# Semaphore waits of the Vector engine around the shared PSUM bank in the gate/up units of the feed-forward layer

A Trainium2 kernel in raw Bass, reviewed for correctness before it was run.

## The reference

~~~python
import math
import jax, jax.numpy as jnp
from jax import lax
import numpy as np
D_MODEL = 1024
BATCH = 1
SEQ = 256
DEPTH = 1
DEC_BATCH = 1
DEC_SEQ = 1024
PAST_LEN = 256
GRID_W = 64
EPS = 1e-6
D_HY = 512
HY_SHORT = 3
N_BANDS = 8
FILT_EMB = 1 + 2 * N_BANDS
FILT_HID = 64
DECAY_SLOW = -math.log(1e-2) / 1.5
DECAY_FAST = -math.log(1e-2) / 0.3
D_FN = 512
N_FN_GROUPS = 4
FN_GROUP = D_FN // N_FN_GROUPS
D_RG = 1024
N_RG_BLOCKS = 8
RG_BLOCK = D_RG // N_RG_BLOCKS
RG_CONV = 4
RG_C = 8.0
D_FF = -(-8 * D_MODEL // (3 * 256)) * 256
D_IN = 3 * D_HY + D_FN + 2 * D_RG + 3 * D_MODEL
SPLITS = (3 * D_HY, 3 * D_HY + D_FN, 3 * D_HY + D_FN + D_RG, 3 * D_HY + D_FN + 2 * D_RG)
kernel_name = 'hybrid_hyena_fnet_rglru_prefix_step'
def rmsnorm(x, g):
    xf = x.astype(jnp.float32)
    y = xf * lax.rsqrt(jnp.mean(xf * xf, axis=-1, keepdims=True) + EPS)
    return (y * g.astype(jnp.float32)).astype(x.dtype)
def depthwise_conv(x, w, b, pad_l, pad_r):
    L = x.shape[1]
    xp = jnp.pad(x, ((0, 0), (pad_l, pad_r), (0, 0)))
    out = b
    for k in range(w.shape[0]):
        out = out + xp[:, k:k + L] * w[k]
    return out
def hyena_filters(L, fw1, fb1, fw2, fb2, fw3, ffreq):
    f32 = jnp.float32
    t = jnp.arange(L, dtype=f32) / L
    ang = 2.0 * math.pi * t[:, None] * jnp.arange(1, N_BANDS + 1, dtype=f32)
    feats = jnp.concatenate([t[:, None], jnp.sin(ang), jnp.cos(ang)], axis=-1)
    freq = ffreq.astype(f32)
    h = jnp.sin(freq * (feats @ fw1.astype(f32) + fb1.astype(f32)))
    h = jnp.sin(freq * (h @ fw2.astype(f32) + fb2.astype(f32)))
    h = (h @ fw3.astype(f32)).reshape(L, 2, 2, D_HY)
    deltas = jnp.linspace(DECAY_SLOW, DECAY_FAST, D_HY, dtype=f32)
    h = h * jnp.exp(-t[:, None] * deltas)[:, None, None, :]
    fwd = h[:, :, 0]
    bwd = h[1:, :, 1][::-1]
    k = jnp.concatenate([fwd, jnp.zeros((1, 2, D_HY), f32), bwd], axis=0)
    k = k * lax.rsqrt(jnp.sum(k * k, axis=0, keepdims=True) + EPS)
    return jnp.fft.rfft(k, axis=0)
def fft_conv(z, kf):
    L = z.shape[1]
    zf = jnp.fft.rfft(z, n=2 * L, axis=1)
    return jnp.fft.irfft(zf * kf, n=2 * L, axis=1)[:, :L]
def hyena_branch(u, conv_w, conv_b, kf, bias):
    u = depthwise_conv(u, conv_w, conv_b, HY_SHORT // 2, HY_SHORT - 1 - HY_SHORT // 2).astype(jnp.float32)
    v, x1, x2 = jnp.split(u, 3, axis=-1)
    bias = bias.astype(jnp.float32)
    z = x1 * (fft_conv(v, kf[:, 0]) + bias[0] * v)
    z = x2 * (fft_conv(z, kf[:, 1]) + bias[1] * z)
    return z
def fnet_branch(u):
    B, L, _ = u.shape
    g = u.astype(jnp.float32).reshape(B, L, N_FN_GROUPS, FN_GROUP)
    return jnp.real(jnp.fft.fft2(g, axes=(1, 3), norm='ortho')).reshape(B, L, D_FN)
def _lin_combine(e1, e2):
    a1, b1 = e1
    a2, b2 = e2
    return a1 * a2, a2 * b1 + b2
def rglru_scan(x, w_r, b_r, w_i, b_i, lam, h0, reverse, reset):
    f32 = jnp.float32
    B, L, _ = x.shape
    xb = x.reshape(B, L, N_RG_BLOCKS, RG_BLOCK)
    r = jax.nn.sigmoid(jnp.einsum('blnc,ncd->blnd', xb, w_r.astype(f32)).reshape(B, L, D_RG) + b_r.astype(f32))
    i = jax.nn.sigmoid(jnp.einsum('blnc,ncd->blnd', xb, w_i.astype(f32)).reshape(B, L, D_RG) + b_i.astype(f32))
    log_a = -RG_C * r * jax.nn.softplus(-lam.astype(f32))
    a = jnp.exp(log_a)
    mult = jnp.sqrt(-jnp.expm1(2.0 * log_a))
    if reset:
        mult = mult.at[:, L - 1 if reverse else 0].set(1.0)
    A, Bc = lax.associative_scan(_lin_combine, (a, mult * (i * x)), axis=1, reverse=reverse)
    h = Bc + A * h0[:, None, :]
    final = h[:, 0] if reverse else h[:, -1]
    return h, final
def trunk_layer(x, mod, rg_h0, reset, lp):
    (n1, n2, w_in, hcw, hcb, fw1, fb1, fw2, fb2, fw3, ffreq, hbias, w_a, w_b,
     rcw, rcb, wr, br, wi, bi, lam, w_c, w_o, w_gu, w_down) = lp
    dt = x.dtype
    L = x.shape[1]
    sh1, sc1, g1, sh2, sc2, g2 = jnp.split(mod[:, None, :].astype(dt), 6, axis=-1)
    h = rmsnorm(x, n1) * (1 + sc1) + sh1
    u = h @ w_in
    u_hy, u_fn, u_rx, u_ry, u_g = jnp.split(u, SPLITS, axis=-1)
    kf = hyena_filters(L, fw1, fb1, fw2, fb2, fw3, ffreq)
    y_a = hyena_branch(u_hy, hcw, hcb, kf, hbias).astype(dt) @ w_a
    y_b = fnet_branch(u_fn).astype(dt) @ w_b
    xr = depthwise_conv(u_rx, rcw, rcb, RG_CONV // 2, RG_CONV - 1 - RG_CONV // 2).astype(jnp.float32)
    h_f, s_f = rglru_scan(xr, wr[0], br[0], wi[0], bi[0], lam[0], rg_h0[:, 0], False, reset)
    h_b, s_b = rglru_scan(xr, wr[1], br[1], wi[1], bi[1], lam[1], rg_h0[:, 1], True, reset)
    y_c = ((h_f + h_b).astype(dt) * jax.nn.gelu(u_ry)) @ w_c
    ga, gb, gc = jnp.split(jax.nn.sigmoid(u_g), 3, axis=-1)
    x = x + g1 * ((ga * y_a + gb * y_b + gc * y_c) @ w_o)
    h = rmsnorm(x, n2) * (1 + sc2) + sh2
    gt, up = jnp.split(h @ w_gu, 2, axis=-1)
    x = x + g2 * ((jax.nn.silu(gt) * up) @ w_down)
    return x, jnp.stack([s_f, s_b], axis=1)
def setup_inputs(seed: int = 0) -> dict:
    key = jax.random.key(seed)
    ks = iter(jax.random.split(key, 48))
    def nrm(shape, scale):
        return jax.random.normal(next(ks), shape, jnp.float32) * scale
    D = D_MODEL
    lam_u = jax.random.uniform(next(ks), (DEPTH, 2, D_RG), jnp.float32, 0.9, 0.999)
    return {
        'x_prompt': nrm((BATCH, SEQ, D), 1.0),
        'x_sample': nrm((DEC_BATCH, DEC_SEQ, D), 1.0),
        'c': nrm((DEC_BATCH, D), 1.0),
        'state_rglru': nrm((DEC_BATCH, DEPTH, 2, D_RG), 0.5),
        'c_ctx': nrm((D,), 1.0),
        'norm1_g': 1.0 + nrm((DEPTH, D), 0.02),
        'norm2_g': 1.0 + nrm((DEPTH, D), 0.02),
        'w_ada': nrm((DEPTH, D, 6 * D), 0.5 * D ** -0.5),
        'b_ada': nrm((DEPTH, 6 * D), 0.01),
        'w_in': nrm((DEPTH, D, D_IN), D ** -0.5),
        'hy_conv_w': nrm((DEPTH, HY_SHORT, 3 * D_HY), HY_SHORT ** -0.5),
        'hy_conv_b': nrm((DEPTH, 3 * D_HY), 0.01),
        'hy_f_w1': nrm((DEPTH, FILT_EMB, FILT_HID), FILT_EMB ** -0.5),
        'hy_f_b1': nrm((DEPTH, FILT_HID), 0.1),
        'hy_f_w2': nrm((DEPTH, FILT_HID, FILT_HID), FILT_HID ** -0.5),
        'hy_f_b2': nrm((DEPTH, FILT_HID), 0.1),
        'hy_f_w3': nrm((DEPTH, FILT_HID, 4 * D_HY), FILT_HID ** -0.5),
        'hy_f_freq': 1.0 + nrm((DEPTH, FILT_HID), 0.1),
        'hy_bias': nrm((DEPTH, 2, D_HY), 0.1),
        'w_a': nrm((DEPTH, D_HY, D), D_HY ** -0.5),
        'w_b': nrm((DEPTH, D_FN, D), D_FN ** -0.5),
        'rg_conv_w': nrm((DEPTH, RG_CONV, D_RG), RG_CONV ** -0.5),
        'rg_conv_b': nrm((DEPTH, D_RG), 0.01),
        'rg_wr': nrm((DEPTH, 2, N_RG_BLOCKS, RG_BLOCK, RG_BLOCK), RG_BLOCK ** -0.5),
        'rg_br': nrm((DEPTH, 2, D_RG), 0.01),
        'rg_wi': nrm((DEPTH, 2, N_RG_BLOCKS, RG_BLOCK, RG_BLOCK), RG_BLOCK ** -0.5),
        'rg_bi': nrm((DEPTH, 2, D_RG), 0.01),
        'rg_lam': jnp.log(lam_u) - jnp.log1p(-lam_u),
        'w_c': nrm((DEPTH, D_RG, D), D_RG ** -0.5),
        'w_o': nrm((DEPTH, D, D), D ** -0.5),
        'w_gu': nrm((DEPTH, D, 2 * D_FF), D ** -0.5),
        'w_down': nrm((DEPTH, D_FF, D), D_FF ** -0.5),
        'final_g': 1.0 + nrm((D,), 0.02),
    }
def reference(x_prompt, x_sample, c, state_rglru, c_ctx, norm1_g, norm2_g, w_ada, b_ada, w_in,
              hy_conv_w, hy_conv_b, hy_f_w1, hy_f_b1, hy_f_w2, hy_f_b2, hy_f_w3, hy_f_freq, hy_bias,
              w_a, w_b, rg_conv_w, rg_conv_b, rg_wr, rg_br, rg_wi, rg_bi, rg_lam, w_c, w_o,
              w_gu, w_down, final_g):
    xp = x_prompt
    xs = x_sample
    ctx_states = []
    for l in range(DEPTH):
        lp = (norm1_g[l], norm2_g[l], w_in[l], hy_conv_w[l], hy_conv_b[l], hy_f_w1[l], hy_f_b1[l],
              hy_f_w2[l], hy_f_b2[l], hy_f_w3[l], hy_f_freq[l], hy_bias[l], w_a[l], w_b[l],
              rg_conv_w[l], rg_conv_b[l], rg_wr[l], rg_br[l], rg_wi[l], rg_bi[l], rg_lam[l],
              w_c[l], w_o[l], w_gu[l], w_down[l])
        mod_ctx = jax.nn.silu(c_ctx[None, :]) @ w_ada[l] + b_ada[l]
        mod_lat = jax.nn.silu(c) @ w_ada[l] + b_ada[l]
        xp, st = trunk_layer(xp, mod_ctx, jnp.zeros((xp.shape[0], 2, D_RG), jnp.float32), True, lp)
        ctx_states.append(st)
        xs, _ = trunk_layer(xs, mod_lat, state_rglru[:, l].astype(jnp.float32), False, lp)
    y_prompt = rmsnorm(xp, final_g)
    y_sample = rmsnorm(xs, final_g)
    new_state_rglru = jnp.stack(ctx_states, axis=1).astype(x_prompt.dtype)
    return (y_prompt, y_sample, new_state_rglru)
_drawn_inputs = setup_inputs
def setup_inputs(seed=0):
    import zlib
    import numpy as np
    out = dict(_drawn_inputs(seed))
    spreads = {}
    factors = {'state_rglru': 8.0,
     'norm1_g': 3.687,
     'norm2_g': 8.0,
     'rg_br': 29.325,
     'rg_bi': 26.166,
     'final_g': 7.554,
     'rg_conv_b': 6.258}
    for name, (base, spread) in spreads.items():
        noise = np.random.default_rng([zlib.crc32(name.encode()), seed]).standard_normal(out[name].shape)
        drawn = base * np.exp(spread * noise) if base else spread * noise
        out[name] = __import__('jax').numpy.asarray(drawn.astype(out[name].dtype))
    for name, factor in factors.items():
        out[name] = (out[name] * factor).astype(out[name].dtype)
    return out
~~~

## The kernel before

This version failed with a data race:

~~~text
PsumBankConflict: PSUM bank conflict (core 0): Activation READ(ps) and the earlier DVE READ(ps) both use PSUM bank 0, partitions 0-31, and nothing orders them: the earlier instruction is DVE instruction #2293 and engine Activation is only synchronized with DVE instructions through #2292. Two engines may not access one 2048-byte PSUM bank within the same 32-partition quadrant at the same time, reads included and whether or not their bytes overlap (here partitions 0-127 on DVE and 0-127 on Activation): the bank is one single-ported RAM per partition and the hardware does not arbitrate. On trn2 the NEFF runs to completion and NRT reports TRAINIUM_NC_ERROR_TYPE_PSUM_COLLISION (NRT_EXEC_COMPLETED_WITH_ERR, code 1004), a colliding read can return corrupted data and a colliding Activation or DVE write is mostly dropped; measured for every pairing of a PE write, an Activation read or write and a DVE read or write in one block, clean across quadrants and across banks. Order the two with a semaphore wait, or put them on different banks. (neuron-cc's scheduler fences such pairs, in a pass concourse does not run; Tile serializes the accesses to each PSUM bank.)
Prior Instruction I-12992 : DVE TensorTensor wait:S[a_done]>=3 out=[dt.float32@x1_set+9472:[[10240, 128], [1, 512]]] in=[dt.float32@ps_set:[[4096, 128], [1, 512]], dt.float32@x1_set+9472:[[10240, 128], [1, 512]]] op=AluOpType.add  update:S[c22_made]++1
[cut]
~~~

Parts that the change does not touch are left out, as marked.

~~~python
import math
from contextlib import ExitStack
import numpy as np
import concourse.bass as bass
from concourse import mybir
F32 = mybir.dt.float32
F32R = mybir.dt.float32r
ALU = mybir.AluOpType
ACT = mybir.ActivationFunctionType
AX_X = mybir.AxisListType.X
P = 128
D = 1024
KD = D // P
LAT, CTX = 1024, 256
T = LAT + CTX
NL, NC = LAT // P, CTX // P
NT = NL + NC
PIECES = [(0, 512, 0), (512, 1024, 0), (1024, 1280, 1)]
SEQS = [(0, LAT, 0), (LAT, T, 1)]
D_HY = 512
CH = D_HY // P
D_FF = 2816
FF = D_FF // P
EPS = 1e-6
RG_C = 8.0
FILT_EMB, FILT_HID = 17, 64
FH = 9 + 3
PAD_LAT, PAD_CTX, PAD_T = 2, 2 + LAT + 2, 2 + LAT + 2 + CTX + 2
HALF_GROUPS = 24
ADA_FIRST = 8
ROWS_FIRST = ADA_FIRST // 2
QUAD, QUADS = 32, 4
U_BY_ACT = [n < 2 * KD and n % KD in (1, 3, 5) for n in range(3 * KD)]
def u_made(n, by_act):
    return U_BY_ACT[:n + 1].count(by_act)
HALF_TILES = ((0, 1, 4, 5, 8, 9), (2, 3, 6, 7, 8, 9))
HALF_T = 6 * P
HALF_PIECES = [(0, 512), (512, HALF_T)]
FIRST_MIX = 3
MIX_BANKS = 5
V_N1, V_N2, V_FG, V_BADA = 0, KD, 2 * KD, 3 * KD
V_HY = V_BADA + 48
V_LAM = V_HY + 64
V_HB = V_LAM + 2 * KD
V_SEL = V_HB + 8
V_ALL = V_SEL + 2
R_MATS = 512
R_CONV, R_CONVB, R_BR, R_BI, R_ST = 0, 4, 5, 7, 9
R_VECS = 11
TILES_L1, TILES_L2, TILES_L3 = 16, 16, 24
TILES_A, TILES_C, TILES_O = 4, 8, 8
# ... lines 52 to 54 left out
MIX_TILES = OUT_TILE0 + 2 * TILES_A + TILES_C + TILES_O
OUT_BANKS = 4
OUT_ORDER = [list(range(KD)), list(range(KD)), list(range(1, KD)) + [0]]
NORM_AT = {2: (0,), 3: (1, 2), 4: (3, 4), 5: (5, 6), 6: (7, 8)}
UNITS = FF
HALF = 512
KH = KD // 2
DOWN_TILE0 = MIX_TILES + 2 * UNITS
N_TILES = DOWN_TILE0 + FF
DOWN_FIRST, DOWN_STEP = 2, 4
DOWN_GROUPS = [list(range(0, DOWN_FIRST))] + [list(range(d, d + DOWN_STEP)) for d in range(DOWN_FIRST, FF, DOWN_STEP)]
ACT_ROWS = 8
RAW_SLOTS = 3
END_BANKS = 4
TWO_PI = [6.28125, 0.0019353071795864769]
ROUND = 1.5 * 2.0 ** 23
PI_BELOW = 3.1415925
SCRATCH = [("hy_s", (16, P, T)), ("k_s", (8, P, 2 * FH * P)), ("gate_s", (24, P, T)), ("za_s", (CH, P, T)),
           ("zb_s", (CH, P, T)), ("zc_s", (KD, P, T)), ("act_s", (FF, P, T)),
           ("x1_s", (P, T))]
COS = [math.cos(math.pi * k / 8) for k in range(5)]
SIN = [math.sin(math.pi * k / 8) for k in range(5)]
# ... lines 77 to 241 left out
HAS_IMAG = [1 <= q <= 7 or q == 10 for q in range(FH)]
IMAG_AT = {q: (19 if q == 10 else 11 + q) for q in range(FH) if HAS_IMAG[q]}
SINGLES = (0, 8, 9, 11)
PAIRS = [(2, 4), (6, 10), (1, 3), (5, 7)]
BLOCKS = [((0, 2, 4, 6), slice(0, 8, 2)), ((8, 9, 10, 11), slice(8, 12)), ((1, 3, 5, 7), slice(1, 8, 2))]
def build_program(nc, dr):
    ctx = ExitStack()
    with ctx:
        def sem(name):
            return ctx.enter_context(nc.semaphore(name))
        def sb(stack, name, shape, dt=F32):
            return stack.enter_context(nc.sbuf_tensor(name, shape, dt))
# ... lines 254 to 279 left out
        banks = ctx.enter_context(nc.psum_tensor("ps", [P, 8 * 512], F32))
# ... lines 281 to 433 left out
        def early(name):
            early_sems.append(early_stack.enter_context(nc.semaphore(name)))
# ... lines 436 to 507 left out
        pool_hi = sem("pool_hi")
        a_done, b_done, c_done, d_done = sem("a_done"), sem("b_done"), sem("c_done"), sem("d_done")
        cg_done, cu_done = sem("cg_done"), sem("cu_done")
        a_snapped, p5_snapped = sem("a_snapped"), sem("p5_snapped")
        c11_made, c12_made, c21_made, c22_made = sem("c11_made"), sem("c12_made"), sem("c21_made"), sem("c22_made")
        g0_silu, g1_silu, cg_silu = sem("g0_silu"), sem("g1_silu"), sem("cg_silu")
# ... lines 514 to 526 left out
        FILT_UNIT = (0, 1, 2, 3)
        SQUARES_UNIT = 4
        ROW_UNIT = tuple(range(5, 5 + ROWS_FIRST))
        TURN_UNIT = 5 + ROWS_FIRST
# ... lines 531 to 538 left out
        NORM_BANKS = (1, 2, 3)
        LAST = UNITS - 1
        LAST_GROUP = len(DOWN_GROUPS) - 1
        BANK_A, BANK_B, BANK_C, BANK_D, BANK_CG, BANK_CU = 0, 1, 2, 3, 7, 4
        DIFF = V_HY
        END_SUM = (ps[7][:, 0:8], ps[7][:, 8:16], ps[7][:, 16:20])
        END_RSTD = (ps[4][:, 0:512], ps[5][:, 0:512], ps[6][:, 0:256])
# ... lines 546 to 564 left out
        Z_ORDER = [2, 3, 0, 1] + list(range(4, 16))
# ... lines 566 to 573 left out
        LAST_INVERSE = (u3.bank(14 + 13), u3.nth(CH - 1, 14 + 13) + 1)
# ... lines 575 to 583 left out
        def _(sp):
# ... lines 585 to 772 left out
            load_unit(LAST)
            sp.wait_ge(a_done, 3 * LAST + 1)
            sp.wait_ge(acts_stored, 16 * DOWN_FIRST)
            for d, h in enumerate((h_hi, h_lo)):
# ... lines 777 to 790 left out
            Y_PARTS = ((8,), (4, 8), (2, 4, 6, 8))
# ... lines 792 to 797 left out
        def _(pool):
# ... lines 799 to 880 left out
            for d in range(FF):
# ... lines 882 to 884 left out
                elif d == 1:
                    pool.wait_ge(a_done, 3 * LAST + 2)
                elif g == 1:
                    pool.wait_ge(a_done, 3 * UNITS)
                else:
                    b, use = down_bank(g - 2, 2, KD - 1)
# ... lines 891 to 895 left out
        def _(pe):
# ... lines 897 to 1213 left out
            def up_unit(j, first=False):
# ... lines 1215 to 1224 left out
                else:
                    pe.wait_ge(a_snapped, 3 * j)
                    pe.wait_ge(c22_made, j)
                product(BANK_A, W_G, 0, B11, True, a_done)
                pe.wait_ge(s12_split, j + 1)
                if first:
# ... lines 1231 to 1233 left out
                product(BANK_D, W_S12, 0, T1, True, d_done, t1_ready if first else None)
                pe.wait_ge(a_snapped, 3 * j + 1)
                product(BANK_A, W_S12, HALF, T2, False, a_done, t2_ready if first else None)
                if not first:
                    pe.wait_ge(cg_silu, j)
# ... lines 1239 to 1250 left out
                product(BANK_D, W_S34, HALF, B22, False, d_done, b22_ready if first else None)
                pe.wait_ge(a_snapped, 3 * j + 2)
                product(BANK_A, W_S34, 0, T3, False, a_done, t3_ready if first else None)
            up_unit(0, first=True)
            with pe.Fori(1, UNITS) as j:
# ... lines 1256 to 1301 left out
        def _(act):
# ... lines 1303 to 1614 left out
            ROUND_AT = {3: ((round_b22, 0), (round_t1, 0)), 4: ((round_b22, 1), (round_t1, 1)),
# ... lines 1616 to 1651 left out
            def up_unit(j, first=False, last=False):
# ... lines 1653 to 1656 left out
                else:
                    act.wait_ge(a_done, 3 * j)
                fn(s34_hi[:], s_flat, ACT.Copy).then_inc(s34_rounded, 1)
                act.wait_ge(a_done, 3 * j + 1)
                if not first:
                    act.wait_ge(acts_made, 3 * j)
                fn(p1_s[:], ps[BANK_A][:, 0:HALF], ACT.Copy).then_inc(a_snapped, 1)
                act.wait_ge(d_done, 2 * j + 1)
                if first:
# ... lines 1666 to 1671 left out
                fn(p1_s[:], p1_s[:], ACT.Silu).then_inc(g0_silu, 1)
                act.wait_ge(a_done, 3 * j + 2)
                fn(u2_s[:], ps[BANK_A][:, 0:HALF], ACT.Copy).then_inc(a_snapped, 1)
                if not last:
                    act.wait_ge(s12_made, j + 2)
# ... lines 1677 to 1680 left out
                fn(u2_s[:], u2_s[:], ACT.Silu).then_inc(g1_silu, 1)
                act.wait_ge(a_done, 3 * j + 3)
                fn(act_v[:, 0:HALF], ps[BANK_A][:, 0:HALF], ACT.Copy).then_inc(a_snapped, 1)
            up_unit(0, first=True)
            with act.Fori(1, LAST) as j:
                up_unit(j)
            up_unit(LAST, last=True)
            for d in range(FF):
# ... lines 1689 to 1696 left out
                else:
                    if g == 1:
                        act.wait_ge(act_ready, split_count(DOWN_FIRST - 1))
                        act.wait_ge(a_done, 3 * UNITS)
                    elif g > 1:
                        b, use = down_bank(g - 2, 2, KD - 1)
# ... lines 1703 to 1743 left out
        def _(dve):
# ... lines 1745 to 2098 left out
                    if last and order == 1:
                        dve.wait_ge(mix_done[LAST_INVERSE[0]], LAST_INVERSE[1])
                        for n in Z_ORDER[0:4]:
                            split_z(n)
                    for j in range(5):
                        mix_taken(u3, c, j0 + 9 + j)
                    b_at = inverse_places(hy_y)
                    inverse_latent(bf, b_at, places(hy_a, P), places(ztok, P))
                    inverse_context(bf, b_at, places(hy_a, P), places(ztok, P, NL))
                    own.settle()
                    dve.wait_ge(xg_in, 32 * c + 16 * (order + 1))
                    if order == 0:
                        dve.wait_ge(v_in, 16 * c + 16)
                        dve.wait_ge(za_stored, 16 * c + 16)
                    y = ztok[:, 0:NT, :].rearrange("p a c -> p (a c)")
                    for a, e, seq in SEQS:
                        at = bass.ds(4 * c + (16 * order + 2 * seq), 1)
                        own.add(stt(z_b[:, a:e], (v_b, z_b)[order][:, a:e], k_bias[:, at], y[:, a:e],
                                    ALU.mult, ALU.add))
                    own.settle()
                    for a, e, seq in SEQS:
                        at = bass.ds(4 * c + (16 * order + 2 * seq), 1)
                        own.add(stt(z_b[:, a:e], z_b[:, a:e], k_scale[:, at], x_b[:, a:e], ALU.mult, ALU.mult))
                    own.settle()
                    dve.sem_inc(z_ready, 1)
                own.restart()
            with dve.Fori(0, CH - 1) as c:
                l3_pass(c, False)
            l3_pass(CH - 1, True)
            def take_branch(job, m):
                dve.wait_ge(side_in[job % 2], 16 * (job // 2 + 1))
                for b, (a, e, _) in enumerate(PIECES):
                    dve.wait_ge(*branch_done(job, b))
                    dst = x1[:, m, a:e] if job < 8 else side[job % 2][:, a:e]
                    tt(dst, branch_bank(job, b)[:, 0:e - a], side[job % 2][:, a:e],
                       ALU.mult).then_inc(branch_free(job, b)[0], 1)
                if job >= 8:
                    for b in range(3):
                        dve.wait_ge(*branch_free(job, b))
                    tt(x1[:, m, :], x1[:, m, :], side[job % 2][:], ALU.add).then_inc(side_used, 1)
            def split_merged(m):
                dve.wait_ge(mhi_ready, m + 1)
                tt(h_lo[:, m, :], x1[:, m, :], h_hi[:, m, :].bitcast(F32), ALU.subtract).then_inc(m_split, 1)
            for n in range(4, 12):
                take_branch(n - 4, n - 4)
                split_z(n)
            for n in range(12, 16):
                split_z(n)
            for m in range(KD):
                if m == 0:
                    for b in range(3):
                        dve.wait_ge(*branch_free(7, b))
                take_branch(8 + m, m)
            for m in range(KD):
                if m == 0:
                    dve.wait_ge(side_used, KD)
                take_branch(16 + m, m)
                if m:
                    split_merged(m - 1)
            split_merged(KD - 1)
            norm_scale(V_N2, 4 * KD)
            tt(vec[:, DIFF:DIFF + KH], mod[:, 3 * KD + KH:4 * KD, 0], mod[:, 3 * KD:3 * KD + KH, 0],
               ALU.subtract).then_inc(shift_diff, 1)
            def add_square(p, i):
                a, e, _ = PIECES[p]
                dve.wait_ge(sq_ready, KD * (p + 1) + i + 1)
                if p or i > 1:
                    dve.wait_ge(sq_summed, (KD - 1) * p + i - 1)
                tt(sq_sum[p], sq_sum[p], sq_o[:, 0:e - a], ALU.add).then_inc(sq_summed, 1)
            def norm2_root(p):
                a, e, _ = PIECES[p]
                b = NORM_BANKS[p]
                dve.wait_ge(mix_free[b], out_base[b] + 1)
                own(nc.vector.reciprocal(mix(b)[:, 0:e - a], mix(b)[:, 0:e - a]))
            def norm2_part(p, k):
                a, e, seq = PIECES[p]
                if k < KD:
                    if p and k >= 2:
                        dve.wait_ge(h2_ready, norm2_count(p, k - 2))
                    stt(norm2_u(p, k), x1[:, k, a:e], norm_a[:, k, seq:seq + 1],
                        mix(NORM_BANKS[p])[:, 0:e - a], ALU.mult, ALU.mult).then_inc(u2_ready, 1)
                if k:
                    dve.wait_ge(h2_hi, norm2_count(p, k - 1))
                    stt(h_lo[:, k - 1, a:e], norm2_u(p, k - 1), mod[:, 3 * KD + k - 1, seq:seq + 1],
                        h_hi[:, k - 1, a:e].bitcast(F32), ALU.add, ALU.subtract).then_inc(h2_ready, 1)
            def shift(i):
                return mod[:, 3 * KD + KH + i, 0:1]
            def scaled(out, k):
                return stt(out, x1[:, k, HALF:LAT], norm_a[:, k, 0:1], mix(NORM_BANKS[1])[:, 0:HALF],
                           ALU.mult, ALU.mult)
            def make_first(i):
                a, b = t_ab[:, i % 2, :], half_b[i % 2]
                if i >= 2:
                    dve.wait_ge(t3_ready, i - 1)
                own.add(scaled(a, i))
                scaled(b, KH + i).then_inc(b_ready, 1)
                own.settle()
                tt(u_st[:, i, :], a, u_st[:, i, :], ALU.subtract).then_inc(t1_made, 1)
                dve.wait_ge(b_ready, i + 1)
                dve.wait_ge(t1_made, i + 1)
                tt(a, b, a, ALU.subtract).then_inc(t3_made, 1)
            def make_second(i):
                b = half_b[i % 2]
                dve.wait_ge(b22_hi, i + 1)
                stt(B22[i][1], b, shift(i), B22[i][0].bitcast(F32), ALU.add, ALU.subtract).then_inc(b22_ready, 1)
                dve.wait_ge(t1_hi, i + 1)
                tt(T1[i][1], u_st[:, i, :], T1[i][0].bitcast(F32), ALU.subtract).then_inc(t1_ready, 1)
                dve.wait_ge(b22_ready, i + 1)
                tt(b, b, u_st[:, i, :], ALU.subtract).then_inc(t2_made, 1)
                dve.wait_ge(t2_made, i + 1)
                tt(u_st[:, KH + i, :], u_st[:, KH + i, :], b, ALU.subtract).then_inc(t4_made, 1)
            def make_third(i):
                dve.wait_ge(t2_hi, i + 1)
                stt(T2[i][1], half_b[i % 2], shift(i), T2[i][0].bitcast(F32), ALU.add,
                    ALU.subtract).then_inc(t2_ready, 1)
                dve.wait_ge(t3_hi, i + 1)
                stt(T3[i][1], t_ab[:, i % 2, :], vec[:, DIFF + i:DIFF + i + 1], T3[i][0].bitcast(F32), ALU.add,
                    ALU.subtract).then_inc(t3_ready, 1)
            def make_fourth(i):
                dve.wait_ge(t4_hi, i + 1)
                tt(T4[i][1], u_st[:, KH + i, :], T4[i][0].bitcast(F32), ALU.subtract).then_inc(t4_ready, 1)
            g_raw = [w_raw[0][:, 0:HALF], w_raw[0][:, HALF:D]]
            u_raw = [w_raw[1][:, 0:HALF], w_raw[1][:, HALF:D]]
            s_a, s_b = s_raw[:, 0, :], s_raw[:, 1, :]
            raw0 = 8 * MIX_TILES
            def s12_in_place():
                dve.wait_ge(raw_in[1], raw0 + 16)
                own(tt(u_raw[1], u_raw[0], u_raw[1], ALU.add))
                dve.wait_ge(g_split, 1)
                own(tt(g_raw[0], u_raw[1], g_raw[0], ALU.subtract))
                dve.sem_inc(s12_made, 1)
            def make_s12():
                own(tt(s_a, u_raw[0], u_raw[1], ALU.add))
                return tt(s_b, s_a, g_raw[0], ALU.subtract)
            def make_s34():
                own(tt(s_b, g_raw[1], s_b, ALU.subtract))
                tt(s_a, g_raw[0], u_raw[0], ALU.subtract).then_inc(s34_made, 1)
            T_AT = {2: ((make_first, 0),), 3: ((make_first, 1),), 4: ((make_second, 0),), 5: ((make_second, 1),),
                    6: ((make_third, 0),), 7: ((make_first, 2), (make_third, 1), (make_first, 3))}
            for p, (a, e, seq) in enumerate(PIECES):
                for i, m in enumerate(OUT_ORDER[p]):
                    v = KD * p + i
                    b = v % OUT_BANKS
                    dve.wait_ge(x_loaded[m], 32)
                    dve.wait_ge(o_done[b], v // OUT_BANKS + 1)
                    stt(x1[:, m, a:e], ps[b][:, 0:e - a], mod[:, 2 * KD + m, seq:seq + 1], x1[:, m, a:e],
                        ALU.mult, ALU.add).then_inc(o_free[b], 1)
                    if i >= 2:
                        add_square(p, i - 1)
                    if i == KD - 1:
                        add_square(p, i)
                    if p == 1:
                        if i == min(NORM_AT):
                            norm2_root(0)
                        for k in NORM_AT.get(i, ()):
                            norm2_part(0, k)
                    if p == 2:
                        if i == 1:
                            norm2_root(1)
                            dve.wait_ge(mix_free[4], out_base[4])
                        if i == 2:
                            s12_in_place()
                        for made, k in T_AT.get(i, ()):
                            made(k)
            for i in range(2, KH):
                make_second(i)
            for i in range(2, KH):
                make_third(i)
            for i in range(KH):
                make_fourth(i)
            norm2_root(2)
            for k in range(KD + 1):
                norm2_part(2, k)
            for slot in range(2):
                dve.wait_ge(raw_in[slot], raw0 + 32)
            own(make_s12())
            make_s34()
            own.restart()
            def up_unit(j, first=False, last=False):
                if not first:
                    dve.wait_ge(s12_split, j + 1)
                    make_s34()
                dve.wait_ge(a_snapped, 3 * j + 1)
                dve.wait_ge(b_done, j + 1)
                tt(p1_s[:], ps[BANK_B][:, 0:HALF], p1_s[:], ALU.add).then_inc(c11_made, 1)
                if not last:
                    dve.wait_ge(s34_split, j + 1)
                    for slot in range(2):
                        dve.wait_ge(raw_in[slot], 16 * j + (raw0 + 48))
                    own(make_s12())
                    dve.sem_inc(s12_made, 1)
                dve.wait_ge(cg_silu, j + 1)
                dve.wait_ge(cu_done, j + 1)
                tt(act_v[:, LAT:T], act_v[:, LAT:T], ps[BANK_CU][:, 0:CTX], ALU.mult).then_inc(acts_made, 1)
                dve.wait_ge(acts_made, 3 * j + 1)
                dve.sem_inc(cu_used, 1)
                dve.wait_ge(a_snapped, 3 * j + 2)
                dve.wait_ge(d_done, 2 * j + 2)
                tt(u2_s[:], ps[BANK_D][:, 0:HALF], u2_s[:], ALU.add).then_inc(c12_made, 1)
                dve.wait_ge(p5_snapped, j + 1)
                dve.wait_ge(a_done, 3 * j + 3)
                tt(act_v[:, HALF:LAT], ps[BANK_A][:, 0:HALF], act_v[:, HALF:LAT], ALU.add).then_inc(c22_made, 1)
                dve.wait_ge(a_snapped, 3 * j + 3)
                dve.wait_ge(c_done, j + 1)
                tt(act_v[:, 0:HALF], ps[BANK_C][:, 0:HALF], act_v[:, 0:HALF], ALU.add).then_inc(c21_made, 1)
                dve.wait_ge(g1_silu, j + 1)
                dve.wait_ge(c22_made, j + 1)
                tt(act_v[:, HALF:LAT], u2_s[:], act_v[:, HALF:LAT], ALU.mult).then_inc(acts_made, 1)
                dve.wait_ge(g0_silu, j + 1)
                dve.wait_ge(c21_made, j + 1)
                tt(act_v[:, 0:HALF], p1_s[:], act_v[:, 0:HALF], ALU.mult).then_inc(acts_made, 1)
            up_unit(0, first=True)
            own.restart()
            with dve.Fori(1, LAST) as j:
                up_unit(j)
                own.restart()
            up_unit(LAST, last=True)
            def act_remainder(d):
                hi, lo = h_hi[:, act_row(d), :].bitcast(F32), h_lo[:, act_row(d), :]
                if d < DOWN_FIRST:
                    raw = (h_hi, h_lo)[d][:, 0:3, 0:HALF].bitcast(F32)
                    two = [x[:, 0:LAT].rearrange("p (a c) -> p a c", a=2) for x in (lo, hi)]
                    dve.wait_ge(ahi_ready, split_count(d) - 1)
                    tt(two[0], raw[:, 0:2, :], two[1], ALU.subtract).then_inc(act_ready, 1)
                    dve.wait_ge(ahi_ready, split_count(d))
                    tt(lo[:, LAT:T], raw[:, 2, 0:CTX], hi[:, LAT:T], ALU.subtract).then_inc(act_ready, 1)
                else:
                    dve.wait_ge(ahi_ready, split_count(d))
                    tt(lo, act_raw[(d - DOWN_FIRST) % RAW_SLOTS][:], hi, ALU.subtract).then_inc(act_ready, 1)
            def add_down(g, p, m):
                a, e, seq = PIECES[p]
                b, use = down_bank(g, p, m)
                dve.wait_ge(f_done[b], use + 1)
                if g == 0 and p == 0 and m == KD - 1:
                    dve.wait_ge(row_back, 16)
                stt(x1[:, m, a:e], ps[b][:, 0:e - a], mod[:, 5 * KD + m, seq:seq + 1], x1[:, m, a:e],
                    ALU.mult, ALU.add).then_inc(f_free[b], 1)
            for d in range(DOWN_FIRST):
                act_remainder(d)
            for g in range(LAST_GROUP):
                nexts = dict(zip((10, 14, 18, 22) if g == 0 else (2, 5, 8, 11), DOWN_GROUPS[g + 1]))
                for p in range(3):
                    for m in range(KD):
                        add_down(g, p, m)
                        if KD * p + m in nexts:
                            act_remainder(nexts[KD * p + m])
            def add_square_end(p, k):
                dve.wait_ge(sq3_ready, KD * p + k + 1)
                if k >= 2:
                    dve.wait_ge(sq3_summed, (KD - 1) * p + k - 1)
                a, e, _ = PIECES[p]
                tt(sq_end_sum[p], sq_end_sum[p], sq_end[k % 2][:, 0:e - a], ALU.add).then_inc(sq3_summed, 1)
            def end_recip(p):
                a, e, _ = PIECES[p]
                dve.wait_ge(root3_ready, p + 1)
                nc.vector.reciprocal(rstd_end[:, a // 64:e // 64],
                                     rstd_end[:, a // 64:e // 64]).then_inc(recip3_ready, 1)
            def end_scale(p, ks):
                a, e, _ = PIECES[p]
                dve.wait_ge(rstd3_ready, p + 1)
                for k in ks:
                    dve.wait_ge(sq3_ready, KD * p + k + 1)
                    stt(x1[:, k, a:e], x1[:, k, a:e], vec[:, V_FG + k:V_FG + k + 1], END_RSTD[p], ALU.mult,
                        ALU.mult).then_inc(y_out, 1)
            SCALE_AT = {0: (0, 1), 1: (2, 3), 2: (4, 5), 3: (6,), 4: (7,)}
            for p in range(3):
                for m in range(KD):
                    add_down(LAST_GROUP, p, m)
                    if p and m == 0:
                        add_square_end(p - 1, KD - 1)
                    if m >= 2:
                        add_square_end(p, m - 1)
                    if p == 1 and m == 4:
                        end_recip(0)
                    if p == 2 and m == 3:
                        end_recip(1)
                    if p == 2:
                        end_scale(0, SCALE_AT.get(m, ()))
            add_square_end(2, KD - 1)
            end_scale(1, range(0, 5))
            end_recip(2)
            end_scale(1, range(5, KD))
            end_scale(2, range(KD))
def dft_constants():
    f64 = np.float64
    p = np.arange(P, dtype=f64)
    fwd = np.zeros((P, FH, 3, P))
    inv = np.zeros((P, FH, 3, P))
    for q in range(FH):
        n, f1 = (2 * LAT, q) if q < 9 else (2 * CTX, q - 9)
        radix = n // P
        angle = 2 * np.pi * np.outer(p, f1 + radix * p) / n
        fwd[:, q] = np.stack([np.cos(angle), np.sin(angle), -np.sin(angle)], axis=1)
        weight = (1.0 if f1 in (0, radix // 2) else 2.0) / n
        back = angle.T
        inv[:, q] = weight * np.stack([-np.sin(back), np.cos(back), np.sin(back)], axis=1)
    angle = 2 * np.pi * np.outer(p, p) / P
    fn_ch = np.stack([np.sin(angle), np.cos(angle), -np.sin(angle), -np.cos(angle)], axis=1)
    fn_t = np.zeros((P, NT, 2, P))
    for m in range(NT):
        length, f1 = (LAT, m) if m < NL else (CTX, m - NL)
        radix = length // P
        angle = 2 * np.pi * np.outer(p, f1 + radix * p) / length
        fn_t[:, m] = np.stack([np.cos(angle), np.sin(angle)], axis=1) / np.sqrt(length * P)
    return [a.astype(np.float32) for a in (fwd, inv, fn_ch, fn_t)]
def filter_constants():
    f32 = np.float32
    feats, windows = [], []
    deltas = np.linspace(-math.log(1e-2) / 1.5, -math.log(1e-2) / 0.3, D_HY).astype(f32)
    for length in (LAT, CTX):
        t = np.arange(length, dtype=f32) / f32(length)
        ang = f32(2.0 * math.pi) * t[:, None] * np.arange(1, 9, dtype=f32)
        feats.append(np.concatenate([t[:, None], np.sin(ang), np.cos(ang)], axis=-1).T)
        window = np.exp(-t[:, None] * deltas)
        windows.append(window.reshape(length // P, P, CH, P).transpose(2, 1, 0, 3))
    decay = np.concatenate(windows, axis=2).astype(f32)
    return np.concatenate(feats, axis=1).astype(f32), np.concatenate([decay, decay], axis=0)
def columns(v):
    return np.ascontiguousarray(v.reshape(-1, P).T)
def tiles(w):
    n = w.shape[1] // P
    return w.reshape(KD, P, n, P).transpose(2, 1, 0, 3).reshape(n, P, D)
def kernel(x_prompt, x_sample, c, state_rglru, c_ctx, norm1_g, norm2_g, w_ada, b_ada, w_in,
           hy_conv_w, hy_conv_b, hy_f_w1, hy_f_b1, hy_f_w2, hy_f_b2, hy_f_w3, hy_f_freq, hy_bias,
           w_a, w_b, rg_conv_w, rg_conv_b, rg_wr, rg_br, rg_wi, rg_bi, rg_lam, w_c, w_o,
           w_gu, w_down, final_g):
    import concourse.bacc as bacc
    from concourse.bass_utils import run_bass_kernel_spmd
    fwd, inv, fn_ch, fn_t = dft_constants()
    feats, decay = filter_constants()
    feats = np.concatenate([feats[:, t * P:(t + 1) * P] for half in HALF_TILES for t in half], axis=1)
    tokens = np.concatenate([np.asarray(x_sample)[0], np.asarray(x_prompt)[0]], axis=0)
    cond = np.stack([np.asarray(c)[0], np.asarray(c_ctx)])
    t_in = tiles(np.asarray(w_in)[0])
    order = list(range(16)) + [x for n in range(8) for x in (16 + n, 24 + n)] + list(range(32, 56))
    def narrow(w):
        return w.reshape(4, P, 4, 2, P).transpose(2, 1, 3, 0, 4).reshape(4, P, D)
    t_gu, t_down = tiles(np.asarray(w_gu)[0]), np.asarray(w_down)[0].reshape(FF, P, D)
    ffn = [x for j in range(UNITS) for x in (t_gu[j], t_gu[FF + j])] + list(t_down)
    weights = np.concatenate([t_in[order], narrow(np.asarray(w_b)[0]), tiles(np.asarray(w_c)[0]),
                              narrow(np.asarray(w_a)[0]), tiles(np.asarray(w_o)[0]), np.stack(ffn)], axis=0)
    hy = np.concatenate([np.asarray(hy_conv_w)[0], np.asarray(hy_conv_b)], axis=0)
    hy = hy.reshape(4, 12, P).transpose(2, 1, 0)
    plain = np.broadcast_to(np.array([0, 1, 0, 0], np.float32), (P, 4, 4))
    hy = np.concatenate([hy, plain], axis=1).reshape(P, 64)
    lam = np.asarray(rg_lam)[0].reshape(2, KD, P).transpose(2, 1, 0).reshape(P, 16)
    sel = np.zeros((P, 2), np.float32)
    for g in range(QUADS):
        sel[QUAD * g, 0] = sel[QUAD * g + 1, 1] = 1.0
    vec = np.concatenate([columns(np.asarray(norm1_g)[0]), columns(np.asarray(norm2_g)[0]),
                          columns(np.asarray(final_g)), columns(np.asarray(b_ada)[0]), hy, lam,
                          np.asarray(hy_bias)[0].reshape(8, P).T, sel], axis=1)
    wr, wi = np.asarray(rg_wr)[0], np.asarray(rg_wi)[0]
    mats = np.stack([wr[0], wi[0], wr[1], wi[1]], axis=0).transpose(1, 2, 0, 3).reshape(KD, P, 4 * P)
    per_chunk = [np.asarray(rg_conv_w)[0], np.asarray(rg_conv_b), np.asarray(rg_br)[0], np.asarray(rg_bi)[0],
                 np.asarray(state_rglru)[0, 0]]
    vectors = np.concatenate(per_chunk, axis=0).reshape(-1, KD, P).transpose(1, 2, 0)
    rpack = np.concatenate([mats, vectors], axis=2)
    w3 = np.asarray(hy_f_w3)[0].reshape(FILT_HID, 2, 2, CH, P).transpose(1, 3, 0, 2, 4).reshape(8, FILT_HID, 2 * P)
    arrays = {
        "x": tokens.T.reshape(KD, P, T),
        "cvec": cond.reshape(2, KD, P).transpose(2, 1, 0),
        "w_ada": np.asarray(w_ada)[0].reshape(KD, P, HALF_GROUPS, 256).transpose(2, 1, 0, 3)
                 .reshape(HALF_GROUPS, P, KD * 256),
        "weights": weights,
        "vec": vec,
        "rpack": rpack,
        "f_w1": np.asarray(hy_f_w1)[0],
        "f_w2": np.tile(np.asarray(hy_f_w2)[0], (2, 1)),
        "f_vec": np.tile(np.stack([np.asarray(hy_f_b1)[0], np.asarray(hy_f_b2)[0], np.asarray(hy_f_freq)[0]], axis=1),
                         (2, 1)),
        "w3": np.concatenate([w3, w3], axis=1),
        "feats": feats,
        "decay": decay,
        "ident": np.eye(P, dtype=np.float32),
        "fwd": fwd,
        "inv": inv,
        "fn_ch": fn_ch,
        "fn_t": fn_t,
    }
    arrays = {k: np.ascontiguousarray(v) for k, v in arrays.items()}
    nc = bacc.Bacc("TRN2", target_bir_lowering=False, num_devices=1, dynamic_dma_scratch_size=2048)
    dr = {k: nc.dram_tensor(f"in_{k}", v.shape, F32, kind="ExternalInput").ap() for k, v in arrays.items()}
    for name, shape in (("y", (P, KD, T)), ("state_out", (P, KD, 2))):
        dr[name] = nc.dram_tensor(f"out_{name}", shape, F32, kind="ExternalOutput").ap()
    for name, shape in SCRATCH:
        dr[name] = nc.dram_tensor(f"scratch_{name}", shape, F32).ap()
    build_program(nc, dr)
    got = run_bass_kernel_spmd(nc, [{f"in_{k}": v for k, v in arrays.items()}], core_ids=[0]).results[0]
    y = got["out_y"].transpose(1, 0, 2).reshape(D, T).T
    state = got["out_state_out"].transpose(2, 1, 0).reshape(1, 1, 2, D)
    return (np.ascontiguousarray(y[LAT:])[None], np.ascontiguousarray(y[:LAT])[None], np.ascontiguousarray(state))
~~~

## The change

Each gate/up unit forms its outputs with a seven-product Strassen-Winograd scheme. Bank 0 accumulates P1, then P1+P6, then P1+P6+P7, and the Scalar engine copies out each stage. The last stage feeds two outputs: the Scalar engine copies it for C21, and the Vector engine adds it to the saved P5 for C22. The change makes the Vector engine's read of bank 0 wait for the Scalar engine's third copy, so that the two reads of that bank follow one another.

~~~diff
--- before.py
+++ after.py
@@ -2295,11 +2295,10 @@
                 dve.wait_ge(a_snapped, 3 * j + 2)
                 dve.wait_ge(d_done, 2 * j + 2)
                 tt(u2_s[:], ps[BANK_D][:, 0:HALF], u2_s[:], ALU.add).then_inc(c12_made, 1)
                 dve.wait_ge(p5_snapped, j + 1)
-                dve.wait_ge(a_done, 3 * j + 3)
+                dve.wait_ge(a_snapped, 3 * j + 3)
                 tt(act_v[:, HALF:LAT], ps[BANK_A][:, 0:HALF], act_v[:, HALF:LAT], ALU.add).then_inc(c22_made, 1)
-                dve.wait_ge(a_snapped, 3 * j + 3)
                 dve.wait_ge(c_done, j + 1)
                 tt(act_v[:, 0:HALF], ps[BANK_C][:, 0:HALF], act_v[:, 0:HALF], ALU.add).then_inc(c21_made, 1)
                 dve.wait_ge(g1_silu, j + 1)
                 dve.wait_ge(c22_made, j + 1)
~~~

## The check

The check is the build for the chip, then a run in the instruction-level simulator with its race detector on. The run must end, and the outputs must be finite and agree with the reference within bounds. The ways it can end:

A. it passes
B. a data race: two accesses to the same memory (SBUF, PSUM or DRAM) that nothing orders, a PSUM bank conflict among them
C. a semaphore race: a wait that different increments can meet, or an increment or clear that is not ordered with a wait and can change what the wait sees
D. deadlock or hang: instructions wait on each other for ever, whether the build finds the cycle, the simulator stops, or the run times out
E. NaN or inf turns up in an output or on the way
F. wrong values: finite, but they differ from the reference by more than the check allows
G. a read of memory that was never written or still holds another tile's data, or an access out of bounds
H. the build refuses the kernel: no space, an operand or instruction that the hardware rules do not allow, or a check of the builder such as low-precision accumulation
I. the chip stops the program with an error

## The review, before the run

**Bank 0 (`BANK_A`), the place of the reported conflict.** The Trainium skill's PSUM page says that two engines may not touch one bank and quadrant together, reads included. In the old code both readers were released by `a_done >= 3*j + 3`. Now the order is PE's P7, then `a_done` 3j+3, then the ACT copy `fn(act_v[:, 0:HALF], ps[BANK_A]...)`, then `a_snapped` 3j+3, then the DVE add for C22.

- Dropping DVE's direct `a_done` wait loses nothing. ACT passes `a_done >= 3j+3` before the copy whose completion raises `a_snapped`, so PE's write reaches DVE through ACT.
- `a_snapped` rises exactly three times per unit and only ACT raises it. For j=0 the new wait is 3, for j=1 it is 6, and for j=21 it is 66. The value 3j+3 can only mean the third copy of unit j.
- Next trip: PE waits for `a_snapped` 3j and `c22_made` j before it overwrites the bank. ACT's first copy of that trip waits for `a_done` 3j+1, so it follows the previous DVE read through PE.

**Deadlock.** The new edge makes C22 wait for ACT's third copy.

- Before that copy, ACT's visible waits are on `acts_made` 3j, `d_done` 2j+1, `s12_made` j+2 and `a_done`. The hidden lines should add `c11_made` and `c12_made`.
- DVE produces all of its signals among these before the C22 add. `s12_made` j+2 is raised after C11, and C12 precedes the new wait.
- PE's P7 waits for `a_snapped` 3j+2. PE needs `c22_made` only from earlier units.
- The old code already waited for `a_snapped` 3j+3 right after C22, so only the C22 add moved behind it. No visible instruction before ACT's third copy needs this unit's `c22_made`, and a hidden wait on it would have prevented the reported conflict. No cycle.

**`act_v`.** C22 still waits for `p5_snapped` j+1 before it reads columns 512–1023. C21 reads columns 0–511, written by ACT's third copy. The wait for that copy now stands earlier in the same in-order queue, so it still covers C21. The final multiplies wait for `c22_made`, `c21_made`, `g0_silu` and `g1_silu`.

**Other banks.**
- Bank 3 holds P5, read by ACT, then P5+P3, read by DVE after `d_done` 2j+2. The earlier run got through unit 0 of this without a report. In the next trip PE reaches bank 3 after `a_snapped` 3j, which follows ACT's Silu of C12 and so DVE's read.
- Banks 1, 2 and 4 have DVE as their only visible reader in the units. Bank 7 appears to be ACT's.
- The waits for reuse of banks 2 and 4 are partly hidden, but `c21_made` and `cu_used` exist for them.

**SBUF reuse.** `p1_s` and `u2_s` are rewritten only after `acts_made >= 3*j`, which covers both final multiplies of the previous unit. `make_s12` waits for `s34_split` and `make_s34` for `s12_split`, so `s_raw` is not overwritten early.

**Semaphore counts.** `acts_made` rises three times per unit, all from DVE in order. `c22_made` still rises once per unit.

**Numerics.** The algebra holds. S1=A21+A22, S2=S1−A11, S3=A11−A21 and S4=A12−S2. T1=B12−B11, T2=B22−T1 and T3=B22−B12 with the `DIFF` shift. T4 is stored as B21−T2, so adding `BANK_C` gives C21. C22=U3+P5 and C12=U2+P5+P3. The edit moves a wait and changes no value.

**Least trusted place.** The passage from the last unit to the down projection deserves it. PE's first writes to banks 0–7 there must come after unit 21's last reads of those banks, and those lines are left out. The failed run stopped in unit 0, so the later trips and this passage may never have been checked in this form. The new order helps: `c22_made` now also implies that ACT's last read of bank 0 is over.

Chances: A 0.76, B 0.10, C 0.02, D 0.03, E 0.01, F 0.05, G 0.01, H 0.01, I 0.01.

Forecast: A

## The result

The version passed the check. It also gave the right result on a Trainium2 chip.

## Why

**The two readers of bank 0.** The run before the change decides what the fault was. Its report names a DVE read and an Activation read of PSUM bank 0 with nothing between them. The DVE instruction carries `wait:S[a_done]>=3`. That is `3*j + 3` with j = 0, so it is the C22 add of the first unit. The Scalar engine's third copy, `fn(act_v[:, 0:HALF], ps[BANK_A][:, 0:HALF], ACT.Copy)`, was released by the same `a_done` count. Both engines only read, but the Trainium skill's page "PSUM — Partial Sum Buffer" counts two reads of one bank and quadrant as a collision.

After the change the add stands behind `dve.wait_ge(a_snapped, 3 * j + 3)`. The third copy itself carries the increment `.then_inc(a_snapped, 1)`, so the value comes when the copy is complete. Each unit has three such copies, all in the Scalar engine's queue. Therefore 3j+3 can only mean the third copy of unit j: 3, 6, and so on up to 66 for unit 21.

**The dropped `a_done` wait.** DVE must still not read before the Tensor engine has written P7. That order now runs through the Scalar engine: P7 raises `a_done`, the Scalar engine passes `act.wait_ge(a_done, 3 * j + 3)`, copies, and raises `a_snapped`. A count of `3 * j + 2` in the new wait would have broken this. That value is already reached after the second copy, and DVE could have read the bank while P7 was being added (not run).

**Next use of the bank.** The Tensor engine waits for both readers before it writes the bank in the next unit: `pe.wait_ge(a_snapped, 3 * j)` and `pe.wait_ge(c22_made, j)`. The add still raises `c22_made`. The Scalar engine's first copy of the next unit also waits for `acts_made` 3j. DVE issues the last two of the three multiplies that raise it in each unit after the C22 add, so the count 3j cannot be reached before the previous unit's add.

**No cycle.** In DVE's code the C11, `s12_made`, first `acts_made` and C12 steps come before the new wait. The signals from DVE that the Scalar engine visibly needs before its third copy are `acts_made` 3j from earlier units and `s12_made` j+2, and both are raised by then. In the visible lines of its units the Tensor engine asks for `c22_made` only at j, an earlier unit's count. Giving the Scalar engine a wait for `c22_made` of the same unit before its third copy, on top of this change, would have closed a cycle. DVE's add would wait for the copy, and the copy for the add (not run).

**C21 in `act_v`.** The C21 add reads columns 0 to 511, which the third copy writes. It lost the `a_snapped` wait that stood between the C22 add and it. The same wait now stands in front of the C22 add, earlier in the same queue, so it still covers that read.

**Values.** No operand or operation changed. The pass therefore also covers the algebra of the seven products, which the failed run never finished.

**Not settled.** The waits for the second product into bank 3, for the reuse of bank 4, and those at the start of the down projection, are largely in lines left out. The pass shows that the detector found no unordered pair there, but not which of the waits do the work. No run shows what the change costs in time, or whether the opposite order, DVE first and then the Scalar engine, would have served as well.

## On a chip

The simulator's detector reports a pair that nothing orders, while by the Trainium skill's "PSUM — Partial Sum Buffer" page the hardware raises an error only where accesses collide, and a read near the edge of the overlap can be wrong without one. A pass therefore leaves open how the engines' real pace would act on any pair that the detector failed to see. Here the chip run gave the right result; that bank 0 does not depend on the engines' pace rests on the semaphore waits in the code.

## The review in hindsight

The review was right. The deciding step was: "ACT passes `a_done >= 3j+3` before the copy whose completion raises `a_snapped`, so PE's write reaches DVE through ACT." It showed that replacing one wait by the other kept the order after PE's write while adding the missing order between the two readers. The count that `a_snapped` rises "exactly three times per unit" made the new threshold unambiguous. The deadlock step noted that the old code waited for the same value just after the add, which left only the add itself to check.

One argument took a longer way than needed. For the reuse of bank 3 it leaned on "ACT's Silu of C12", whose own wait is in lines left out. The visible `pe.wait_ge(c22_made, j)` closes that point alone. DVE issues the C12 add before the C22 add in its in-order queue, and the Tensor engine passes this wait before it reaches bank 3.

## What to carry to other kernels

When two engines read the same quadrant of one PSUM bank after the same producer, a wait on the producer alone leaves the two reads unordered, and on trn2 they can collide even though nothing is written. Make one reader wait for the increment that the other reader's own instruction carries. Then check that this reader still follows the producer through the chain, that the threshold can be met by only that instruction in every trip, and that the first reader needs nothing that comes after the new wait. When a wait is moved, look at each later instruction that relied on its old place.
